# A change to a kernel

A Trainium2 kernel in raw Bass. Each change is traced through the code before it is run; then its result is given, and at the end why.

## The inputs

From the reference program:

~~~python
D_MODEL = 1024
BATCH = 1
SEQ = 256
DEPTH = 1
MEM_TOKENS = 256
EPS = 1e-6
MLA_HEADS = 8
MLA_NOPE = 64
MLA_ROPE = 32
MLA_V = 64
MLA_Q_RANK = 256
MLA_KV_RANK = 128
ROPE_BASE = 10000.0
Q_BLOCK = 128
HY_WIDTH = D_MODEL - MLA_HEADS * MLA_V
HY_ORDER = 2
HY_DIRS = 2
HY_BANDS = 16
HY_EMB = 1 + 2 * HY_BANDS
HY_FFN = 64
HY_TARGET = 1e-2
HY_FAST_PCT = 0.3
HY_SLOW_PCT = 1.5
OFF_Q = 0
OFF_KV = OFF_Q + MLA_Q_RANK
OFF_KR = OFF_KV + MLA_KV_RANK
OFF_HY = OFF_KR + MLA_ROPE
IN_COLS = OFF_HY + 3 * HY_WIDTH
MEM_HEADS = 4
MEM_HEAD_DIM = D_MODEL // MEM_HEADS
N_GROUPS = 4
EXPERTS_PER_GROUP = 8
TOP_K_IN_GROUP = 2
D_EXPERT = 256
D_MIX = D_MODEL
D_LRU = D_MIX // 2
D_ATTN = D_MIX - D_LRU
N_LRU_BLOCKS = 8
LRU_BLOCK = D_LRU // N_LRU_BLOCKS
CONV_WIDTH = 4
LRU_C = 8.0
N_HEADS = 8
HEAD_DIM = D_ATTN // N_HEADS
MOBA_BLOCK = 256
MOBA_TOPK = 3
Q_CHUNK = 32
REL_BUCKETS = 32
REL_MAX_DIST = 128
N_EXPERTS = N_GROUPS * EXPERTS_PER_GROUP
EXPERT_TOPK = 2
MOE_ROWS = 128
N_MOD = 6
def setup_inputs(seed=0):
    out = dict(first_inputs(seed))
    for name, value in second_inputs(seed + 1).items():
        if name != "x":
            out[name + "_2"] = value
    return out
def setup_inputs(seed=0):
    import zlib
    import numpy as np
    out = dict(_drawn_inputs(seed))
    spreads = {}
    factors = {'q_norm_g': 2.975,
     'hy_freq': 5.737,
     'attn_out_g': 3.166,
     'hy_out_g': 2.954,
     'cross_norm_g': 8.0,
     'mem_norm_g': 5.685,
     'ffn_norm_g': 3.702,
     'b_route_group': 7.656,
     'b_route_expert': 4.25,
     'final_norm_g': 20.798,
     'b_ada_2': 3.617,
     'conv_b_2': 8.0,
     'w_gate_a_2': 3.259,
     'b_gate_a_2': 64.0,
     'b_gate_x_2': 23.312,
     'rel_bias_2': 2.814,
     'norm_lru_g_2': 94.589,
     'norm_attn_g_2': 79.118,
     'ln1_b_2': 2.69,
     'b_router_group_2': 38.42,
     'b_router_expert_2': 60.756,
     'ln2_b_2': 2.76}
    for name, (base, spread) in spreads.items():
        noise = np.random.default_rng([zlib.crc32(name.encode()), seed]).standard_normal(out[name].shape)
        drawn = base * np.exp(spread * noise) if base else spread * noise
        out[name] = __import__('jax').numpy.asarray(drawn.astype(out[name].dtype))
    for name, factor in factors.items():
        out[name] = (out[name] * factor).astype(out[name].dtype)
    return out
~~~

## The kernel

This version passes the check below. Parts that the changes do not touch are left out, as marked.

~~~python
import itertools
from contextlib import ExitStack
import concourse.bass as bass
import numpy as np
from concourse import mybir
F32 = mybir.dt.float32
F32R = mybir.dt.float32r
I32 = mybir.dt.int32
ALU = mybir.AluOpType
ACT = mybir.ActivationFunctionType
AXX = mybir.AxisListType.X
P = 128
S = 256
D = 1024
KD = D // P
TT = S // P
# ... lines 17 to 88 left out
    scale = (NOPE + ROPE) ** -0.5
# ... lines 90 to 120 left out
UNITS = [("filt", 2048 + 2048 + 512 + 256 + 256 + 64 + 64), ("lat", KD * LAT), ("hy0", KD * HW), ("hy1", KD * HW), ("hy2", KD * HW),
# ... lines 122 to 150 left out
def _moe_stages(b):
    one = b == 1
    return [(f"rT{b}", 4, *(() if one else ((7, 4, 5, 6),)))] + [("adac8", 1)] * one + [(f"rt{b}", 1, *(() if one else ((4,),))), (f"rl{b}", 1, ((3,), (5,))[b - 1])] + [("adac9", 1)] * one \
        + ([("cnt1", 1)] if one else [("sct2", 4, (0, 1, 2, 3)), ("cnt2", 1, (6,)), ("g2r", 2, (7, 4))]) \
        + [(f"gx{b}", 8, ((3, 4, 5, 6, 7, 0, 1, 2), (4, 5, 6, 7, 4, 5, 6, 7))[b - 1])] \
        + ([("bias", 1, (5,)), ("slots1", 1, (0,)), ("sct1", 4, (1, 2, 3, 4))] if one else [("slots2", 1, (5,))])
STAGES += _moe_stages(1)
STAGES += [("ada10", 1, (1,)), ("ada11", 1, (2,))]
STAGES += [("uT", 4, (3, 4, 5, 6)), ("xl", 2, (7, 0)), ("adac10", 1, (1,)), ("adac11", 1, (2,)), ("aq", 2, (3, 4)),
# ... lines 160 to 179 left out
LAST["ada0"] = LAST["ada1"]
LAST.update({f"win{_i}": (_st, 1) for _i, _st in enumerate(("xl", "yl", "aq", "ak", "av"))})
LAST.update({"wp0": ("wpb1", 0), "wp1": ("wpb1", 1)})
MIX = {(0, 0): ("wpb0", 0), (0, 1): ("wpc0", 0), (1, 0): ("wpb1", 0), (1, 1): ("wpb1", 1)}
SPLIT = ["lat", "hy0", "hy1", "hy2", "mk0", "mk1", "mv0", "mv1", "wo0", "wo1", "mq0", "mq1", "mo0", "mo1",
         "win0", "win2", "win3", "win1", "win4", "wp0", "wp1"]
CHUNKS = KD // 2
PARTS = [(_s, _c) for _s in SPLIT[:-3] for _c in range(CHUNKS)] \
# ... lines 188 to 196 stand in the diff
    for name, w in order:
        if name == tag:
            return n + (w if t is None else t + 1)
        n += w
    raise KeyError(tag)
def two_blocks(nc, A, out):
    ctx = ExitStack()
    with ctx:
# ... lines 205 to 207 left out
        def sem(name):
            if name not in made:
                made[name] = ctx.enter_context(nc.semaphore(name))
            return made[name]
        tab = sb("tab", [P, NTAB])
        col = sb("col", [P, NCOL])
        X = sb("X", [P, TT, D])
        ROW = sb("ROW", [P, TT * D])
# ... lines 216 to 223 left out
        with ExitStack() as again:
# ... lines 225 to 227 left out
            HTf = twice("HT", [P, KD * S])
            XNf = twice("XN", [P, TT * D])
            arena = twice("arena", [P, AR])
        rounded = {t.name: sb(t.name + "_r", shape, F32R)
                   for t, shape in ((ring, [P, RING, SLOT]), (HTf, [P, KD * S]), (XNf, [P, TT * D]), (arena, [P, AR]))}
# ... lines 233 to 236 left out
        HT = three(HTf[:, :], KD)
        XN = three(XNf[:, :], TT)
# ... lines 239 to 267 left out
        still = area(12288, 384)
# ... lines 269 to 278 left out
        QT, KT = three(HTf[:, :], H1), three(XNf[:, :], H1)
        AO, skip = three(ROW[:, 0:1024], TT), three(ROW[:, 1024:2048], ORDER)
# ... lines 281 to 307 left out
        diag2, g2half = three(HTf[:, 0:1024], KD), HTf[:, 1024:1536]
# ... lines 309 to 334 left out
        def full(last, stage, j=0):
# ... lines 336 to 340 left out
        def free(last, stage, j=0):
            last.then_inc(sem(f"bank_free{place(stage, j)[0]}"), 1)
        def ready(eng, stage, j=0):
            b, use = place(stage, j)
            eng.wait_ge(sem(f"bank_free{b}"), use + 1)
# ... lines 346 to 367 left out
        def part_at(name, c):
            cols = (dict(UNITS + UNITS2)[name]) // KD
            u = ring[:, slot(PLACE[name]), :]
            hi = KD * cols + (c % 2) * 2 * cols
            return three(u[:, 2 * c * cols:(2 * c + 2) * cols], 2), three(u[:, hi:hi + 2 * cols], 2)
        def chunks_to(name, c):
            return PARTS.index((name, c)) + 1
        def high(act, name, chunks):
            arrived(act, name)
            for c in chunks:
                if c >= 2:
                    if name in ("wp0", "wp1") and c == 3:
                        got(act, f"wpa{name[2]}", 1)
                    else:
                        act.wait_ge(sem("w_used"), 2 * SPLIT.index(name) + c - 1 - (name == "wp1"))
# ... lines 383 to 386 left out
        def low(dve, name, chunks):
            for c in chunks:
                dve.wait_ge(sem("w_high"), chunks_to(name, c))
                w, h = part_at(name, c)
                nc.vector.tensor_tensor(R(w), w, R(h), ALU.subtract).then_inc(sem("w_low"), 1)
# ... lines 392 to 399 left out
        ssq_f, sum_f, eps_f, dev_f, dev_u, scale_f = [stat(n) for n in (4, 2, 2, 2, 2, 2)]
# ... lines 401 to 404 left out
        mv_ = [three(stat(4), TT) for _ in range(4)]
        rstd_n = [stat(2) for _ in range(4)]
# ... lines 407 to 409 left out
        sum_z, half_z, mean_z, ssq_z = [{at: bn_[at[0]][at[1]][:, q:q + 1] for at in MEANS} for q in (9, 8, 10, 11)]
# ... lines 411 to 432 left out
        fifth_gu, fifth_down = (XNf[:, :], HTf[:, :]), area(KD * SORTED + NPAIR, SLOT - GU)
# ... lines 434 to 437 left out
        def _(sp):
# ... lines 439 to 494 left out
            for t in range(TT):
                sp.dma_start(X[:, t, :], A["x"][t * P:(t + 1) * P, :]).then_inc(sem(f"x_in{t}"), 16)
# ... lines 497 to 522 left out
        def _(pe):
            mm, tr = nc.tensor.matmul, nc.tensor.transpose
            def occupy(stage, j, n, w=ident, x=T("iota")[:, 0:256]):
                b, use = place(stage, j)
                if use:
                    pe.wait_ge(sem(f"bank_free{b}"), use)
                for _ in range(n):
                    mm(bank[b][:, 0:256], w, x, start=True, stop=True)
            def transposed(stage, src, n, ready_sem):
                ps = [take(pe, stage, j) for j in range(n // 2)]
                for t in range(TT):
                    pe.wait_ge(sem("normed"), upto(NORMS, ready_sem, t))
                    for k in range(n):
                        last = tr(ps[k // 2][:, (k % 2) * S + t * P:(k % 2) * S + (t + 1) * P],
                                  src[:, t, k * P:(k + 1) * P], ident)
                        if t == TT - 1 and k % 2:
                            full(last, stage, k // 2)
# ... lines 540 to 549 left out
            def token_out(stage, units, x, x_low, src, banks=((0, 1), (2, 3)), between=lambda c: None):
                for name, js in zip(units, banks):
                    cols = dict(UNITS + UNITS2)[name] // KD
# ... lines 553 to 592 left out
            pe.wait_ge(sem("still"), 1)
# ... lines 594 to 765 left out
            for j in range(4):
                ps = take(pe, "mixT", j)
                src, c = (AO, 2 * j) if j < 2 else (Z, 2 * j - 4)
                for a in range(2):
                    for t in range(TT):
                        pe.wait_ge(sem("normed"), upto(NORMS, "ao_n" if j < 2 else "z_n", t))
# ... lines 772 to 805 left out
            occupy("mo", 0, 2)
# ... lines 807 to 818 left out
            def moe(b):
                if b == 2:
                    occupy("rT2", 0, 18)
                transposed(f"rT{b}", XN, KD, f"xn_r{b}")
# ... lines 823 to 842 left out
                def start_sum(js):
                    for j in js:
                        acc[j] = take(pe, f"sct{b}", j)
                        mm(acc[j][:, :], ident if b == 1 else alpha, X[:, j // 2, (j % 2) * 512:(j % 2 + 1) * 512],
                           start=True, stop=False)
                if b == 2:
                    pe.wait_ge(sem("diag2"), 1)
                    start_sum((0, 1))
                    occupy("cnt2", 0, 2)
                    pe.wait_ge(sem("diag2"), 2)
                    gate_row("g2r", diag2)
                else:
                    occupy("cnt1", 0, 8)
# ... lines 856 to 864 left out
                occupy(f"gx{b}", 0, 6 if b == 1 else 1)
# ... lines 866 to 881 left out
                if b == 1:
                    pe.wait_ge(sem("onehot"), 32)
                    pe.wait_ge(sem("mask_row"), 1)
                    ps = take(pe, "bias")
                    full(mm(ps[0:H1, :], relb[0:BUCKETS + 1, :], oneh[0:BUCKETS + 1, :], start=True, stop=True), "bias")
# ... lines 887 to 889 left out
                if b == 1:
                    occupy("sct1", 2, 3)
# ... lines 892 to 919 left out
                def down(w, hb=hb, d_bank=d_bank):
                    for f in range(2):
                        for half in range(2):
                            o = f * D + half * 512
# ... lines 924 to 943 left out
                def to_tokens(i, end=False):
                    for u in (y_high, y_low):
                        for t in range(TT):
                            for h in range(2):
                                rows = slice(64 * h, 64 * h + 64)
                                last = mm(acc[2 * t + h][:, :], R(onto[b][rows, i, t * P:(t + 1) * P]), R(u[rows, :]),
                                          start=False, stop=end and u is y_low)
                                if end and u is y_low:
# ... lines 952 to 973 left out
                def step(e, r, first=()):
# ... lines 975 to 996 left out
                    if 1 not in first:
                        pe.wait_ge(sem(f"hb{b}"), e)
                        if b == 1 and isinstance(e, int) and e == 1:
                            ready(pe, "bias")
# ... lines 1001 to 1036 left out
                if b == 2:
                    last_to_tokens()
                else:
                    pe.wait_ge(sem("hb1"), last_step + 1)
                    down(down_arrived(last_step, last_step % RING)).then_inc(sem("down_done1"), 1)
                    kept_warm(4)
                    pe.wait_ge(sem("y_low1"), last_step + 1)
                    to_tokens(last_step % 2, True)
# ... lines 1045 to 1053 stand in the diff
            channel_out("aq", ["win2"], HT, low_x, banks_of("uT"))
            pe.wait_ge(sem("gates_w"), 16)
            for j in range(2):
                ready(pe, "xl", j)
            for stage, o in (("ga", 0), ("gx", 4 * P)):
                for j in range(2):
                    ps = take(pe, stage, j)
                    for a in range(2):
                        i = 2 * j + a
                        last = mm(ps[:, a * S:(a + 1) * S], ROW[:, o + i * P:o + (i + 1) * P], xc[:, i, :],
                                  start=True, stop=True)
                    full(last, stage, j)
            channel_out("ak", ["win3"], HT, low_x, banks_of("uT"))
# ... lines 1067 to 1073 left out
            def first_scores(c):
                if c == 1:
# ... lines 1076 to 1079 left out
                    occupy("aT0", 0, 4)
            channel_out("yl", ["win1"], HT, low_x, banks_of("uT"))
            token_out("av", ["win4"], HT, low_x, banks_of("uT"), between=first_scores)
# ... lines 1083 to 1116 left out
            def beside(h):
                if h == 0:
                    occupy("ap0", 0, 2)
# ... lines 1120 to 1126 left out
                elif h in (4, 5):
                    if h == 4:
                        occupy("ap2", 0, 2)
# ... lines 1130 to 1168 left out
        def _(act):
            A_ = nc.scalar.activation
            steps = [0]
            def link(ins):
                steps[0] += 1
                ins.then_inc(sem("act_step"), 1)
                act.wait_ge(sem("act_step"), steps[0])
            squared = [0]
            def square(junk_, src, total):
# ... lines 1178 to 1180 left out
                A_(junk_, src, ACT.Square, accum_out=total).then_inc(sem("squares"), 1)
# ... lines 1182 to 1185 left out
            def channel_evac(stage, dst, n, scale, bias=None, even=0):
                for j in range(even, n, 2):
                    ps = got(act, stage, j)
                    for a in range(2):
                        k = 2 * j + a
                        src = ps[:, a * S:(a + 1) * S]
                        if scale is None:
                            last = A_(dst[:, k, :], src, ACT.Copy)
                        elif bias is None:
                            last = A_(dst[:, k, :], src, ACT.Copy, scale=scale(k))
                        else:
                            last = A_(dst[:, k, :], src, ACT.Identity, scale=scale(k), bias=bias(k))
# ... lines 1198 to 1201 left out
            def hyena_conv(third):
                if third:
                    got(act, f"hyT{third - 1}", 1)
                for j in range(2):
                    ps = got(act, f"hy{third}", j)
                    for a in range(2):
                        i = 4 * third + 2 * j + a
                        A_(conv_t[:, 2 * j + a, :], ps[:, a * S:(a + 1) * S], ACT.Identity,
                           scale=C("hy_conv_w", 12 + i), bias=C("hy_conv_b", i)).then_inc(sem("mid_tap"), 1)
# ... lines 1211 to 1219 left out
            def high_evac(stage, dst, n, scale, bias=None):
                for j in (range(n) if isinstance(n, int) else n):
                    ps = got(act, stage, j)
                    for a in range(2):
                        k = 2 * j + a
                        src = ps[:, a * S:(a + 1) * S]
                        if scale is None:
                            last = A_(R(dst[:, k, :]), src, ACT.Copy)
                        elif bias is None:
                            last = A_(R(dst[:, k, :]), src, ACT.Copy, scale=scale(k))
                        else:
                            last = A_(R(dst[:, k, :]), src, ACT.Identity, scale=scale(k), bias=bias(k))
# ... lines 1232 to 1241 left out
            squares("x", lambda t: X[:, t, :], lambda t: XN[:, t, :], ssq_x,
# ... lines 1243 to 1293 left out
            def mla_exp(h):
                ps = got(act, f"sc{h}")
                act.wait_ge(sem("neg_max"), h + 1)
                for t in range(TT):
                    last = A_(prob[:, h % 2, t, :], ps[:, t * S:(t + 1) * S], ACT.Exp, bias=nmax[:, h, t:t + 1],
                              accum_out=rsum[:, h, t:t + 1])
# ... lines 1300 to 1340 left out
            def half_squares(stage, u, t, sums):
                ready(act, stage, 2 * u + t)
                cols = slice(u * 512, (u + 1) * 512)
                square(XN[:, t, cols], X[:, t, cols], sums[:, 2 * u + t:2 * u + t + 1])
            def deviations(stage, sums, eps, dev, n):
                for t in range(TT):
# ... lines 1347 to 1349 left out
                    A_(dev[:, t:t + 1], sums[:, 2 + t:3 + t], ACT.Sqrt, scale=1.0 / D, bias=eps[:, t:t + 1]
                       ).then_inc(sem("dev"), 1)
# ... lines 1352 to 1357 left out
            link(A_(idle, eps_2, ACT.Sqrt))
# ... lines 1359 to 1373 left out
            for h in range(XH):
# ... lines 1375 to 1378 left out
                for t in range(TT):
                    last = A_(prob[:, h % 2, t, :], ps[:, t * S:(t + 1) * S], ACT.Exp, bias=xmax[:, h, t:t + 1],
                              scale=float(XHD ** -0.5), accum_out=xsum[:, h, t:t + 1])
# ... lines 1382 to 1401 left out
            link(A_(idle, eps_2, ACT.Sqrt))
# ... lines 1403 to 1405 left out
            def moe(b):
# ... lines 1407 to 1413 left out
                A_(R(xn_high[:, 0, :]), XN[:, 0, :], ACT.Copy).then_inc(sem("xn_high"), 1)
                ps = got(act, f"rt{b}")
                free(A_(turned, ps[:, 0:S], ACT.Copy), f"rt{b}")
                A_(R(xn_high[:, 1, :]), XN[:, 1, :], ACT.Copy).then_inc(sem("xn_high"), 1)
# ... lines 1418 to 1430 left out
                for k in range(0, KD, 2):
                    ps = got(act, f"gx{b}", k)
                    if shift is None:
                        last = A_(xsT[:, k, 0:NPAIR], ps[:, :], ACT.Copy, scale=gain(k))
                    else:
                        last = A_(xsT[:, k, 0:NPAIR], ps[:, :], ACT.Identity, scale=gain(k), bias=shift(k))
                    free(last, f"gx{b}", k)
                if b == 1:
                    ps = got(act, "bias")
                    free(A_(brow[0:H1, :], ps[0:H1, :], ACT.Copy), "bias")
                    ready(act, "bias")
# ... lines 1442 to 1493 left out
                        gate_silu().then_inc(sem(f"extra_s{b}"), 1)
                        if b == 1:
                            act.wait_ge(sem("extra_down1"), j + 2)
                        else:
                            act.wait_ge(sem("extra_d2"), j * 3 + 1)
                        high_part(0).then_inc(sem(f"extra_d{b}"), 1)
                link(A_(idle, eps_2, ACT.Sqrt))
                if b == 1:
# ... lines 1502 to 1520 stand in the diff
                act.dma_start(BT[:, :, o:o + nk], bass.AP(bias_rows.tensor, P, [[1, P], [2 * S, H1], [1, nk]])
                              ).then_inc(sem("bias_in"), 16)
            act.wait_ge(sem("mod"), 1)
            for j in range(4):
                ps = got(act, "uT", j)
                for a in range(2):
                    k = 2 * j + a
                    src = ps[:, a * S:(a + 1) * S]
                    last = A_(low_x[:, k, :], src, ACT.Identity, scale=mod[:, 8 + k:9 + k], bias=mod[:, k:k + 1])
# ... lines 1530 to 1534 left out
            for j in range(2):
                ps = got(act, "xl", j)
                for a in range(2):
                    i = 2 * j + a
                    A_(xc[:, i, :], ps[:, a * S:(a + 1) * S], ACT.Identity, scale=C("conv_w_2", 12 + i),
                       bias=C("conv_b_2", i)).then_inc(sem("last_tap"), 1)
            high(act, "win2", (2, 3))
            high(act, "win3", (0, 1))
            for stage, dst, bias in (("ga", rg, "b_gate_a_2"), ("gx", ig, "b_gate_x_2")):
                for j in range(2):
                    ps = got(act, stage, j)
                    for a in range(2):
                        i = 2 * j + a
                        last = A_(dst[:, i, :], ps[:, a * S:(a + 1) * S], ACT.Sigmoid, bias=C(bias, i))
# ... lines 1549 to 1561 left out
            A_(th[:, :, :], th[:, :, :], ACT.Sqrt).then_inc(sem("mult"), 1)
# ... lines 1563 to 1569 left out
            def a_exp(h):
# ... lines 1571 to 1573 left out
                A_(prob2[:, h % 2, 0:P], score[:, 0:P], ACT.Exp, bias=amax[:, h, 0:1],
                   accum_out=asum[:, h, 0:1]).then_inc(sem("a_prob"), 1)
                A_(prob2[:, h % 2, P:P + S], score[:, P:P + S], ACT.Exp, bias=amax[:, h, 1:2],
                   accum_out=asum[:, h, 1:2]).then_inc(sem("a_prob"), 1)
            def attention_out(i):
# ... lines 1579 to 1581 left out
                A_(th[:, i, :], ps[:, 0:S], ACT.Square).then_inc(sem("squared"), 1)
# ... lines 1583 to 1587 left out
            for i in range(4):
                A_(sq[:, i, :], hh[:, i, :], ACT.Square).then_inc(sem("squared"), 1)
            a_exp(1)
            copies("av", [V2[:, t, :] for t in range(TT)])
            for h in range(H1):
# ... lines 1593 to 1604 left out
                if h == 6:
                    high(act, "wp1", (3,))
                    act.wait_ge(sem("zeros"), 1)
                    link(A_(idle, eps_2, ACT.Sqrt))
            attention_out(3)
            ready(act, "ass")
            A_(dev_a, eps_a, ACT.Sqrt).then_inc(sem("dev"), 1)
            def deviation_of(i, t):
                act.wait_ge(sem("moments"), MOMENTS.index((i, t)) + 1)
                A_(dev_n[i][:, t:t + 1], mv_[i][:, t, 1:2], ACT.Sqrt, bias=eps_2).then_inc(sem("dev"), 1)
            junk2 = area(14336, 1024)
            def statistics(i, t):
                act.wait_ge(sem("mean"), MEANS.index((i, t)) + 1)
                link(A_(junk2, X[:, t, :], ACT.Square, bias=mean_z[i, t], accum_out=ssq_z[i, t]))
                A_(dev_n[i][:, t:t + 1], ssq_z[i, t], ACT.Sqrt, scale=1.0 / D, bias=eps_2).then_inc(sem("dev"), 1)
# ... lines 1620 to 1625 left out
            for u in range(2):
                ps = got(act, "sct2", 2 + u)
                A_(behind[:, u, 0:512], ps[:, :], ACT.Copy, accum_out=z[:, u:u + 1]).then_inc(sem("squares"), 1)
            deviation_of(3, 0)
            act.wait_ge(sem("squares"), squared[0] + 2)
            link(A_(z[:, 2:3], z[:, 0:1], ACT.Copy, scale=-1.0 / D))
            A_(mean_z[3, 1], z[:, 1:2], ACT.Identity, scale=-1.0 / D, bias=z[:, 2:3]).then_inc(sem("mean"), 1)
            act.wait_ge(sem("mean"), MEANS.index((3, 1)) + 1)
            for u in range(2):
                ps = got(act, "sct2", 2 + u)
                A_(behind[:, 2 + u, 0:512], ps[:, :], ACT.Square, bias=mean_z[3, 1], accum_out=z[:, 3 + u:4 + u]
                   ).then_inc(sem("squares"), 1)
                act.wait_ge(sem("squares"), squared[0] + 3 + u)
            link(A_(z[:, 5:6], z[:, 3:4], ACT.Identity, scale=1.0 / D, bias=eps_2))
            A_(dev_n[3][:, 1:2], z[:, 4:5], ACT.Sqrt, scale=1.0 / D, bias=z[:, 5:6]).then_inc(sem("dev"), 1)
        @block.vector
        def _(dve):
            V = nc.vector
            V.memset(still, 0.0).then_inc(sem("still"), 1)
            steps = [0]
            def link(ins):
                steps[0] += 1
                ins.then_inc(sem("dve_step"), 1)
                dve.wait_ge(sem("dve_step"), steps[0])
# ... lines 1650 to 1653 left out
            def normalised(tag, src, dst, rstd, done):
                dve.wait_ge(sem("roots"), upto(ROOTS, tag))
                for t in range(TT):
                    V.tensor_scalar(dst(t), src(t), rstd[:, t:t + 1], None, ALU.mult).then_inc(sem("normed"), 1)
                norm_done(done)
            def moments_of(i, t):
                link(V.bn_stats(bn_[i][t][:, 0:6], X[:, t, 0:512]))
                link(V.bn_stats(bn_[i][t][:, 6:12], X[:, t, 512:1024]))
                V.bn_aggr(mv_[i][:, t, :], bn_[i][t][:, :].rearrange("p (a b) -> p a b", a=2)).then_inc(sem("moments"), 1)
            def moments(i):
                for t in range(TT):
                    moments_of(i, t)
            def channel_evac(stage, dst, n, scale, bias=None, even=1):
                for j in range(even, n, 2):
                    ps = got(dve, stage, j)
                    for a in range(2):
                        k = 2 * j + a
                        src = ps[:, a * S:(a + 1) * S]
                        if scale is None:
                            last = V.tensor_copy(dst[:, k, :], src)
                        elif bias is None:
                            last = V.tensor_scalar(dst[:, k, :], src, scale(k), None, ALU.mult)
                        else:
                            last = V.tensor_scalar(dst[:, k, :], src, scale(k), bias(k), ALU.mult, ALU.add)
                    free(last, stage, j)
            x_highs = [0]
            def low_evac(stage, hi, dst, n, scale, bias=None, early=True):
                if not early:
                    got(dve, stage, n - 1)
                for j in (range(n) if isinstance(n, int) else n):
# ... lines 1684 to 1686 left out
                    for a in range(2):
                        k = 2 * j + a
                        src = ps[:, a * S:(a + 1) * S]
                        if scale is None:
                            last = V.tensor_tensor(R(dst[:, k, :]), src, R(hi[:, k, :]), ALU.subtract)
                        elif bias is None:
                            last = V.scalar_tensor_tensor(out=R(dst[:, k, :]), in0=src, scalar=scale(k), in1=R(hi[:, k, :]),
                                                          op0=ALU.mult, op1=ALU.subtract)
                        else:
                            link(V.tensor_scalar(dst[:, k, :], src, scale(k), bias(k), ALU.mult, ALU.add))
                            last = V.tensor_tensor(R(dst[:, k, :]), dst[:, k, :], R(hi[:, k, :]), ALU.subtract)
                    free(last, stage, j)
            def sine_argument(stage, bias, freq):
                ps = got(dve, stage)
                y, n = arg[0:FFN, :], turn[0:FFN, :]
                free(V.tensor_scalar(y, ps[0:FFN, 0:S], C(bias, 0, 1, FFN), freq, ALU.add, ALU.mult), stage)
                ready(dve, stage)
                link(V.tensor_scalar(n, y, float(1 / TWO_PI), MAGIC, ALU.mult, ALU.add))
                link(V.tensor_scalar(n, n, MAGIC, None, ALU.subtract))
# ... lines 1706 to 1709 left out
            def lru_scale():
                dve.wait_ge(sem("lam_one"), 1)
                link(V.tensor_scalar(den, one_y, 1.0, None, ALU.subtract))
# ... lines 1713 to 1753 left out
            def filter_parts(n, ts):
                for t in ts:
# ... lines 1756 to 1768 left out
                    V.tensor_tensor(odd[n][:, t, :], filt_f, filt_b, ALU.subtract).then_inc(sem("parts"), 1)
# ... lines 1770 to 1875 left out
            def residual(stage, units, tag, sums, eps, beside=lambda: None):
                low(dve, units[0], (2, 3))
                low(dve, units[1], (0, 1))
                for j in range(4):
                    if j == 2:
                        low(dve, units[1], (2, 3))
                        dve.wait_ge(sem("squares"), upto(SQUARES, tag, 1))
                        V.tensor_scalar(eps, sums[:, 0:2], 1.0 / D, EPS1, ALU.mult, ALU.add).then_inc(sem("eps"), 1)
# ... lines 1884 to 1888 left out
            def scaled(tag, dev, rstd, done):
                for t in range(TT):
                    dve.wait_ge(sem("dev"), DEVS.index((tag, t)) + 1)
                    link(V.reciprocal(rstd[:, t:t + 1], dev[:, t:t + 1]))
                    V.tensor_scalar(XN[:, t, :], X[:, t, :], rstd[:, t:t + 1], None, ALU.mult).then_inc(sem("normed"), 1)
# ... lines 1894 to 1949 left out
            def moe(b):
# ... lines 1951 to 1956 left out
                def split_low(t):
                    dve.wait_ge(sem("xn_high"), TT * (b - 1) + t + 1)
                    V.tensor_tensor(R(xn_low[:, t, :]), XN[:, t, :], R(xn_high[:, t, :]), ALU.subtract
# ... lines 1960 to 1983 left out
                V.tensor_tensor(m2, i2, m1, ALU.subtract).then_inc(sem("logits"), 1)
                V.tensor_tensor(cand4, lgg, gmx.unsqueeze(2).broadcast_to([P, TT, G]), ALU.subtract
# ... lines 1986 to 1993 left out
                link(V.tensor_tensor(starts, incl, counts, ALU.subtract))
# ... lines 1995 to 2013 left out
                link(V.tensor_tensor(posm, posm, starts.unsqueeze(1).broadcast_to([P, TT, NE]), ALU.subtract))
# ... lines 2015 to 2020 left out
                def sorted_out(k):
                    ps = got(dve, f"gx{b}", k)
                    if shift is None:
# ... lines 2024 to 2054 left out
                def to_slots(e, i, first=False, lists=listed, column=None):
                    if not first:
                        dve.wait_ge(sem(f"to_tokens{b}"), e - 1)
                    V.tensor_copy(cur[:, i, :], lists[:, bass.ds(e if column is None else column, 1), :].rearrange("p e c -> p (e c)")
# ... lines 2059 to 2061 left out
                def gated(i, bank=None):
                    return V.scalar_tensor_tensor(out=y_gated, in0=(d_bank if bank is None else bank)[:, :], scalar=cur[:, i, 1:2], in1=g2half,
                                                  op0=ALU.mult, op1=ALU.mult)
                def y_rest(i):
                    if b == 2:
                        return V.tensor_tensor(R(y_low), y_gated, R(y_high), ALU.subtract)
                    return V.scalar_tensor_tensor(out=R(y_low), in0=d_bank[:, :], scalar=cur[:, i, 1:2], in1=R(y_high),
                                                  op0=ALU.mult, op1=ALU.subtract)
# ... lines 2070 to 2098 left out
                def extra_counts():
# ... lines 2100 to 2103 left out
                    link(V.tensor_tensor(xe1, xi1, x1, ALU.subtract))
                def extra_slots():
# ... lines 2106 to 2108 left out
                    link(V.tensor_tensor(tm, slots, each(xe1), ALU.subtract))
# ... lines 2110 to 2161 left out
                if b == 2:
# ... lines 2163 to 2173 left out
                    V.tensor_tensor(R(y_last_low), y_gated, R(y_last), ALU.subtract).then_inc(sem("y_low2"), 1)
# ... lines 2175 to 2197 left out
                        V.tensor_scalar(R(onto[b][:, xi, :]), iota[:, 0:S], cur[:, xi, 0:1], None, ALU.is_equal)
                        dve.wait_ge(sem(f"extra_s{b}"), j + 1)
                        times_up(hb_x[b]).then_inc(sem(f"extra_h{b}"), 1)
                        if b == 2:
                            dve.wait_ge(sem("extra_down2"), j + 2)
                            gated(xi).then_inc(sem("extra_d2"), 1)
                        dve.wait_ge(sem(f"extra_d{b}"), j * (b + 1) + b)
                        y_rest(xi).then_inc(sem(f"extra_d{b}"), 1)
# ... lines 2206 to 2240 stand in the diff
            for j in range(4):
                x_highs[0] += 1
                dve.wait_ge(sem("x_high"), x_highs[0])
                pair = slice(2 * j, 2 * j + 2)
                link(V.tensor_copy(R(HT[:, pair, :]), low_x[:, pair, :]))
                free(V.tensor_tensor(R(low_x[:, pair, :]), low_x[:, pair, :], R(HT[:, pair, :]), ALU.subtract), "uT", j)
                if j == 0:
                    low(dve, "win0", (1,))
            V.tensor_tensor(diag1, idb, mod[:, 16:24].unsqueeze(2).broadcast_to([P, KD, P]), ALU.mult
                            ).then_inc(sem("diag1"), 1)
            dve.wait_ge(sem("dev"), DEVS.index("f") + 1)
# ... lines 2252 to 2254 left out
            for j in range(2):
                ps = got(dve, "xl", j)
# ... lines 2257 to 2268 left out
                free(last, "xl", j)
# ... lines 2270 to 2287 left out
            dve.wait_ge(sem("mult"), 1)
# ... lines 2289 to 2312 left out
            def a_norm(h):
                dve.wait_ge(sem("a_prob"), TT * (h + 1))
                link(V.reciprocal(ainv[:, h, :], asum[:, h, :]))
                for t, cols in enumerate((slice(0, P), slice(P, P + S))):
                    p = prob2[:, h % 2, cols]
                    V.tensor_scalar(p, p, ainv[:, h, t:t + 1], None, ALU.mult).then_inc(sem("a_norm"), 1)
            def attention_low(i):
# ... lines 2320 to 2322 left out
                free(V.scalar_tensor_tensor(out=R(ao_low[:, i, :]), in0=ps[:, 0:S], scalar=C("norm_attn_g_2", i),
                                            in1=R(aoT[:, i, :]), op0=ALU.mult, op1=ALU.subtract), f"ap{i}")
            mix = [gy[:, 2 * t:2 * t + 2, :].rearrange("p a b -> p (a b)") for t in range(TT)]
            def wp_lru(u, ts):
                cols = slice(u * 512, (u + 1) * 512)
                for t in ts:
                    ps = got(dve, f"wpa{u}", t)
                    link(V.scalar_tensor_tensor(out=mix[t], in0=ps[:, :], scalar=rstd_a[:, 2 + t:3 + t],
                                                in1=g1row[:, cols], op0=ALU.mult, op1=ALU.mult))
                    x = X[:, t, cols]
# ... lines 2333 to 2336 left out
            def wp_attention(t):
                for u in range(2):
                    x = X[:, t, u * 512:(u + 1) * 512]
                    ps = got(dve, *MIX[t, u])
                    free(V.scalar_tensor_tensor(out=x, in0=ps[:, :], scalar=rstd_a[:, t:t + 1], in1=x,
                                                op0=ALU.mult, op1=ALU.add, accum_out=(sum_z, half_z)[u][1, t]), *MIX[t, u])
                for u in range(2):
                    ready(dve, *MIX[t, u])
                V.tensor_scalar(mean_z[1, t], sum_z[1, t], half_z[1, t], -1.0 / D, ALU.add, ALU.mult).then_inc(sem("mean"), 1)
# ... lines 2346 to 2352 left out
            for i in range(4):
                last = V.scalar_tensor_tensor(out=R(lo_low[:, i, :]), in0=hh[:, i, :], scalar=C("norm_lru_g_2", i),
                                              in1=R(loT[:, i, :]), op0=ALU.mult, op1=ALU.subtract)
# ... lines 2356 to 2406 left out
            dve.wait_ge(sem("dev"), DEVS.index("a") + 1)
            link(V.reciprocal(rstd_a[:, 0:2], dev_a))
            def root(i, t):
                dve.wait_ge(sem("dev"), DEVS.index((i, t)) + 1)
                link(V.reciprocal(rstd_n[i][:, t:t + 1], dev_n[i][:, t:t + 1]))
            def mid_norm(t):
                dve.wait_ge(sem("rows"), 48)
                dve.wait_ge(sem("mean"), MEANS.index((1, t)) + 1)
                link(V.scalar_tensor_tensor(out=XN[:, t, :], in0=X[:, t, :], scalar=mean_z[1, t],
                                            in1=ROW[:, 0:1024], op0=ALU.add, op1=ALU.mult))
                root(1, t)
                V.scalar_tensor_tensor(out=X[:, t, :], in0=XN[:, t, :], scalar=rstd_n[1][:, t:t + 1],
                                       in1=ROW[:, 1024:2048], op0=ALU.mult, op1=ALU.add, accum_out=sum_z[2, t]
                                       ).then_inc(sem("x_mid"), 1)
                dve.wait_ge(sem("x_mid"), t + 1)
                V.tensor_scalar(mean_z[2, t], sum_z[2, t], -1.0 / D, None, ALU.mult).then_inc(sem("mean"), 1)
# ... lines 2423 to 2426 left out
            for t in range(TT):
                root(2, t)
                V.tensor_scalar(XN[:, t, :], X[:, t, :], mean_z[2, t], rstd_n[2][:, t:t + 1], ALU.add, ALU.mult
                                ).then_inc(sem("normed"), 1)
# ... lines 2431 to 2433 left out
            def last_norm(t, mean, sub):
                for u in range(2):
                    ps = got(dve, "sct2", 2 * t + u)
                    cols = slice(u * 512, (u + 1) * 512)
                    link(V.scalar_tensor_tensor(out=X[:, t, cols], in0=ps[:, :], scalar=mean,
                                                in1=ROW[:, cols], op0=sub, op1=ALU.mult))
                root(3, t)
                for u in range(2):
                    cols = slice(u * 512, (u + 1) * 512)
                    V.scalar_tensor_tensor(out=X[:, t, cols], in0=X[:, t, cols], scalar=rstd_n[3][:, t:t + 1],
                                           in1=ROW[:, 1024 + u * 512:1536 + u * 512], op0=ALU.mult, op1=ALU.add
# ... lines 2445 to 2448 left out
            V.bn_aggr(mv_[3][:, 0, :], bn_[3][0][:, :].rearrange("p (a b) -> p a b", a=2)).then_inc(sem("moments"), 1)
            dve.wait_ge(sem("moments"), MOMENTS.index((3, 0)) + 1)
            last_norm(0, mv_[3][:, 0, 0:1], ALU.subtract)
            dve.wait_ge(sem("mean"), MEANS.index((3, 1)) + 1)
            dve.wait_ge(sem("dev"), DEVS.index((3, 1)) + 1)
            last_norm(1, mean_z[3, 1], ALU.add)
        @block.gpsimd
        def _(pool):
            G_ = nc.gpsimd
            steps = [0]
            def link(ins):
                steps[0] += 1
                ins.then_inc(sem("pool_step"), 1)
                pool.wait_ge(sem("pool_step"), steps[0])
# ... lines 2463 to 2486 left out
            root(["x"], ssq_x, rstd_x, D, EPS1, "x")
# ... lines 2488 to 2502 left out
            root(["m"], ssq_m, rstd_m, D, EPS1, "m")
            root(["ao"], ssq_o[:, 0:2], rstd_o[:, 0:2], HW, EPS1, "ao")
            root(["z"], ssq_o[:, 2:4], rstd_o[:, 2:4], HW, EPS1, "z")
            for j in range(2):
                ready(pool, "mixT", j)
            broadcast_row(ROW[:, 0:1024], "final_norm_g", D, "rows")
            got(pool, "rt1")
            pool.dma_start(oneh, A["onehot"]).then_inc(sem("onehot"), 16)
            pool.dma_start(relb[0:BUCKETS, :], A["rel_bias_2"]).then_inc(sem("onehot"), 16)
            G_.memset(relb[BUCKETS:BUCKETS + 1, :], NEG).then_inc(sem("mask_row"), 1)
            pool.wait_ge(sem("mask_row"), 1)
            pool.wait_ge(sem("moments"), TT)
            pool.dma_start(ROW[:, 0:1024], A["gates_w"]).then_inc(sem("gates_w"), 16)
            for j in range(2):
                got(pool, "gx", j)
            broadcast_row(ROW[:, 0:1024], "ln1_g_2", D, "rows")
            broadcast_row(ROW[:, 1024:2048], "ln1_b_2", D, "rows")
            ready(pool, "lss")
            root([], ssq_a[:, 2:4], rstd_a[:, 2:4], HW, EPS2, "lru")
            pool.wait_ge(sem("x_mid"), TT)
            broadcast_row(ROW[:, 0:1024], "ln2_g_2", D, "rows")
            broadcast_row(ROW[:, 1024:2048], "ln2_b_2", D, "rows")
def _ktiles(w):
# ... lines 2526 to 2531 left out
def _experts(gate, up, down):
# ... lines 2533 to 2537 left out
    out[:, :, KD * 512:] = down.reshape(n, FE // P, P, D).transpose(0, 2, 1, 3).reshape(n, P, -1)
    return out
def _arrays(i):
# ... lines 2541 to 2545 left out
    cols = []
    for name, w in COLS:
        v = g[name]
        if name in ("hy_b1", "hy_b2", "hy_freq"):
            cols.append(_padded(v.reshape(w, FFN).T))
        else:
            cols.append(v.reshape(w, P).T)
    a["col"] = np.concatenate(cols, 1)
# ... lines 2554 to 2565 left out
    for name, key in (("mk", None), ("mv", None), ("wo", "w_out"), ("mq", "w_mq"), ("mo", "w_mo"), ("wp", "w_out_2")):
        w = g["w_mkv"][0][:, :D] if name == "mk" else g["w_mkv"][0][:, D:] if name == "mv" else g[key][0]
# ... lines 2568 to 2583 left out
    a["experts"] = _experts(g["w_gate"][0].reshape(NE, D, FE), g["w_up"][0].reshape(NE, D, FE),
                            g["w_down"][0].reshape(NE, FE, D))
    a["experts_2"] = _experts(g["w1_2"][0], g["w3_2"][0], g["w2_2"][0])
    return {k: np.ascontiguousarray(v) for k, v in a.items()}
def kernel(**inputs):
# ... lines 2589 to 2594 left out
    out = nc.dram_tensor("out", (S, D), F32, kind="ExternalOutput").ap()
    two_blocks(nc, aps, out)
    r = run(nc, [arrays], core_ids=[0])
    return r.results[0]["out"].reshape(1, S, D)
~~~

## The check

Each version is built for the chip and then run in the instruction-level simulator with its race detector on. The run must end, and the outputs must be finite and agree with the reference within bounds. A version can fail by a data race, a semaphore race, a deadlock, NaN or inf, wrong values, a read of memory that it has not written, or a refusal by the build. The simulator fills memory that was never written with NaN and refuses most reads of bytes that still belong to an earlier tile. The race detector takes semaphore waits and drains, with what follows from them, as order. Queue order serves between TensorE's matmuls and transposes, except in the row-tile case below; on another engine it does not order a compute instruction's write after an earlier compute instruction's read, whatever the distance. It also counts as data races, when nothing orders them, two engines on one PSUM bank and 32-partition quadrant, reads included; two matmuls from different row tiles of one tiling mode into one bank and quadrant; and two Pool instructions in which different Q7 cores both read or both write the same 16 partitions, the cores being counted from each operand's start partition. A wait on an engine's compute instruction covers its earlier compute instructions. Most reads of SBUF or PSUM bytes last written under another tensor's name are refused, padding included.

## Change 1, to the kernel above

~~~diff
--- before.py
+++ after.py
@@ -188,9 +188,9 @@
     + [(_s, _c) for _s, _c0 in (("win4", 0), ("wp0", 0), ("win4", 2), ("wp1", 0), ("wp0", 2), ("wp1", 2)) for _c in (_c0, _c0 + 1)]
 SQUARES = [("x", 2), ("l", 4), ("m", 2), ("ao", 2), ("z", 2), ("c", 4), ("r", 4), ("f", 4)]
 ROOTS = [(_t, 1) for _t in ("x", "lq", "lkv", "m", "ao", "z", "lru")]
-MOMENTS = [(0, 0), (0, 1), (3, 0)]
+MOMENTS = [(0, 1), (3, 0)]
 DEVS = [("c", 0), ("c", 1), ("r", 0), ("r", 1), (0, 0), (0, 1), "f", "a", (1, 0), (1, 1), (2, 0), (2, 1), (3, 0), (3, 1)]
-MEANS = [(1, 0), (1, 1), (2, 0), (2, 1), (3, 1)]
+MEANS = [(0, 0), (1, 0), (1, 1), (2, 0), (2, 1), (3, 1)]
 NORMS = [(_t, 2) for _t in ("xn_x", "xn_m", "ao_n", "z_n", "xn_c", "xn_r1", "xn_u", "xn_r2")]
 def upto(order, tag, t=None):
     n = 0
@@ -1045,9 +1045,8 @@
             moe(1)
             occupy("xl", 0, 4)
             ada(10)
+            transposed("uT", XN, KD, "xn_u")
             ada(11)
-            transposed("uT", XN, KD, "xn_u")
-            occupy("xl", 0, 4)
             channel_out("xl", ["win0"], HT, low_x, banks_of("uT"))
             ada_col(10)
             ada_col(11)
@@ -1502,19 +1501,19 @@
                     act.wait_ge(sem("to_tokens1"), n + NE - 1)
                     weigh(NE - 1, (NE - 1) % 2)
             moe(1)
-            def deviation(t):
-                act.wait_ge(sem("moments"), t + 1)
-                ready(act, "sct1", 2 * t + 1)
-                A_(dev_u[:, t:t + 1], mv_[0][:, t, 1:2], ACT.Sqrt, bias=eps_f[:, t:t + 1]).then_inc(sem("dev"), 1)
             for j in range(4):
                 ps = got(act, "sct1", j)
                 if j % 2:
                     act.wait_ge(sem("f_gain"), j)
                 square(HTf[:, 1536:2048], ps[:, :], ssq_f[:, j:j + 1])
-                if j == 2:
-                    deviation(0)
+            act.wait_ge(sem("mean"), MEANS.index((0, 0)) + 1)
+            link(A_(HTf[:, 0:1024], X[:, 0, :], ACT.Square, bias=mean_z[0, 0], accum_out=ssq_z[0, 0]))
+            ready(act, "sct1", 1)
+            A_(dev_u[:, 0:1], ssq_z[0, 0], ACT.Sqrt, scale=1.0 / D, bias=eps_f[:, 0:1]).then_inc(sem("dev"), 1)
+            act.wait_ge(sem("moments"), MOMENTS.index((0, 1)) + 1)
+            ready(act, "sct1", 3)
+            A_(dev_u[:, 1:2], mv_[0][:, 1, 1:2], ACT.Sqrt, bias=eps_f[:, 1:2]).then_inc(sem("dev"), 1)
             high(act, "win0", (0, 1))
-            deviation(1)
             A_(dev_f, eps_f, ACT.Sqrt, scale=float(1 / (EPS2 * ALPHA ** 2))).then_inc(sem("dev"), 1)
             act.wait_ge(sem("bias_out"), 16)
             for o, nk in ((0, S), (S, P)):
@@ -2206,35 +2205,41 @@
                 if b == 1:
                     low_part(last_step, last_step % 2)
             moe(1)
-            def gained(j):
+            def gained(j, total=None):
                 ps = got(dve, "sct1", j)
                 if j % 2 == 0:
                     dve.wait_ge(sem("squares"), upto(SQUARES, "f", j))
                 cols = slice((j % 2) * 512, (j % 2 + 1) * 512)
-                V.tensor_tensor(X[:, j // 2, cols], ps[:, :], ROW[:, cols], ALU.mult).then_inc(sem("f_gain"), 1)
-            def gained_moments(t):
-                dve.wait_ge(sem("f_gain"), 2 * t + 2)
-                moments_of(0, t)
+                if total is None:
+                    last = V.tensor_tensor(X[:, j // 2, cols], ps[:, :], ROW[:, cols], ALU.mult)
+                else:
+                    last = V.scalar_tensor_tensor(out=X[:, j // 2, cols], in0=ps[:, :], scalar=1.0, in1=ROW[:, cols],
+                                                  op0=ALU.mult, op1=ALU.mult, accum_out=total)
+                last.then_inc(sem("f_gain"), 1)
+            def residual_eps(t):
                 dve.wait_ge(sem("squares"), upto(SQUARES, "f", 2 * t + 1))
                 free(V.tensor_tensor(sum_f[:, t:t + 1], ssq_f[:, 2 * t:2 * t + 1], ssq_f[:, 2 * t + 1:2 * t + 2], ALU.add),
                      "sct1", 2 * t)
                 ready(dve, "sct1", 2 * t)
                 free(V.tensor_scalar(eps_f[:, t:t + 1], sum_f[:, t:t + 1], EPS2 / D, EPS2 * EPS1, ALU.mult, ALU.add),
                      "sct1", 2 * t + 1)
-            def block2_start(t):
+            def block2_start(t, mean, sub):
                 dve.wait_ge(sem("dev"), DEVS.index((0, t)) + 1)
                 link(V.reciprocal(rstd_n[0][:, t:t + 1], dev_u[:, t:t + 1]))
-                V.tensor_scalar(XN[:, t, :], X[:, t, :], mv_[0][:, t, 0:1], rstd_n[0][:, t:t + 1],
-                                ALU.subtract, ALU.mult).then_inc(sem("normed"), 1)
+                V.tensor_scalar(XN[:, t, :], X[:, t, :], mean, rstd_n[0][:, t:t + 1], sub, ALU.mult).then_inc(sem("normed"), 1)
             dve.wait_ge(sem("rows"), 16)
-            gained(1)
-            gained(0)
-            gained_moments(0)
+            gained(1, half_z[0, 0])
+            gained(0, sum_z[0, 0])
+            dve.wait_ge(sem("f_gain"), 2)
+            V.tensor_scalar(mean_z[0, 0], sum_z[0, 0], half_z[0, 0], -1.0 / D, ALU.add, ALU.mult).then_inc(sem("mean"), 1)
             gained(3)
-            block2_start(0)
             gained(2)
-            gained_moments(1)
-            block2_start(1)
+            residual_eps(0)
+            dve.wait_ge(sem("f_gain"), 4)
+            moments_of(0, 1)
+            residual_eps(1)
+            block2_start(0, mean_z[0, 0], ALU.add)
+            block2_start(1, mv_[0][:, 1, 0:1], ALU.subtract)
             norm_done("xn_u")
             low(dve, "win0", (0,))
             idb = ident.unsqueeze(1).broadcast_to([P, KD, P])
~~~

### Trace

1. Diff inventory, in order.
 - Tables: `MOMENTS` goes from three entries to `[(0, 1), (3, 0)]`; `MEANS` gains `(0, 0)` in front. Touches the counts of semaphores `moments` and `mean`, and adds a `(0, 0)` key to `sum_z`, `half_z`, `mean_z`, `ssq_z`.
 - TensorE: `transposed("uT", ...)` moves ahead of `ada(11)`; one `occupy("xl", 0, 4)` goes.
 - ScalarE: `deviation` removed; row 0 gets a Square with bias and `accum_out`, junk in `HTf[:, 0:1024]`, then a Sqrt; row 1 keeps the bn path with a table index.
 - VectorE: `gained` may take `total`; `gained_moments` splits into `residual_eps` and an explicit `moments_of(0, 1)`; `block2_start` takes mean and operation; call order changes.
 - GpSimd: no hunk.

2. Statistics tiles. `sum_z[0,0]` is column 9 of `bn_[0][0]`, `half_z` 8, `mean_z` 10, `ssq_z` 11. Do bn_stats overwrite them? `bn_stats` for (0, 0) is gone, and `moments_of(0, 1)` writes `bn_[0][1]`. The columns are written by DVE (9, 8, 10) and ACT (11) before they are read. Distinct columns, closed.

3. VectorE order in trips. gained(1) raises `f_gain` to 1, gained(0) to 2, and `dve.wait_ge(sem("f_gain"), 2)` covers both accumulator outputs before `mean_z` is formed. The following gained(3) makes 3, gained(2) makes 4, and the wait for 4 precedes `moments_of(0, 1)`, which reads X row 1. The value is -(sum+half)/1024, so `ALU.add` in `block2_start(0, ...)` is the right sign. The ACT Square with that bias sums (x-mean)^2, and scale 1/D plus eps matches the variance form.

4. PSUM collisions among `sct1` banks 1, 2, 3, 4. ACT squares j=0 while DVE reads j=1: different banks. DVE gained(0) waits for the f count of square 0. ACT square 1 waits for `f_gain` 1, which is gained(1). ACT square 2 has no gain wait, and DVE then reads j=3. ACT square 3 waits for `f_gain` 3, which gained(3) supplies; gained(2) waits for square 2. No bank is read by both at once.

5. Can ACT and DVE wait on each other here? ACT square 3 needs `f_gain` 3, and DVE reaches it needing only squares up to 0. `residual_eps(1)` needs all four squares and nothing of `dev`. ACT then waits for `mean` 1, already raised, and for the eps frees. DVE's `block2_start(0)` waits for the (0, 0) `dev`, issued by ACT after `ready(act, "sct1", 1)`. No cycle. Each `sct1` bank is still freed once: 2t by `sum_f`, 2t+1 by `eps_f`.

6. The new junk write to `HTf[:, 0:1024]`. Earlier TensorE readers: `got(act, "sct1", j)` waits on matmuls issued after them, and matmuls complete in program order by the Trainium skill's TensorE page. Earlier DVE accesses are covered by the `mean` wait. Later `HT` writers on DVE follow `x_high`, raised by ACT after the linked Square. Closed.

7. TensorE move. `ada11` sits in bank 2 and `uT` in banks 3 to 6, so no bank changes its order of uses. `uT` waits for `normed`, from `block2_start`, which does not need `ada(11)`. The removed `occupy` was only extra matmuls into the `xl` bank ahead of its real use; `ada` and `channel_out` bodies are left out, but nothing printed ties them to it.

8. Renumbered waits. `mean`: users print `MEANS.index(...) + 1`; (1,0) becomes 2 with one more earlier increment, and (3,1) becomes 6. Consistent.
 `moments`: increments now are `moments_of(0, 1)` making 1, and the `bn_aggr` for (3, 0) making 2. ACT waits `MOMENTS.index((0, 1)) + 1` = 1; the final DVE wait `MOMENTS.index((3, 0)) + 1` = 2. Does any wait use a literal? GpSimd has `pool.wait_ge(sem("moments"), TT)` with TT = S // P = 2, and no hunk touches it.

9. Before the change, 2 was reached by (0, 0) and (0, 1), the point at which ROW was no longer read by `gained`. Now `moments` stays at 1 after `moments_of(0, 1)`. The second increment is the `bn_aggr` on `mv_[3][:, 0, :]`, near the end of the VectorE stream. Could another call raise it? The old table had three entries, matched by the two block-start moments plus (3, 0), and its last wait expected exactly 3 after them. No additional producer fits.

10. Following the Pool. It stops at that wait, ahead of `pool.dma_start(ROW[:, 0:1024], A["gates_w"]).then_inc(sem("gates_w"), 16)`. TensorE, after `channel_out("aq", ...)`, executes `pe.wait_ge(sem("gates_w"), 16)`: the value is 0 and only that DMA raises it. So `ga`, `gx` and all later matmuls never issue.
 VectorE cannot reach (3, 0) either: `mid_norm` comes before it and waits `rows` for 48. `rows` stands at 16 from `final_norm_g`; the other 32 come from the `ln1_g_2` and `ln1_b_2` broadcasts, both behind the blocked Pool wait.
 The cycle is Pool waits for `moments` 2, VectorE waits for `rows` 48, which Pool must issue; TensorE is stuck beside them on `gates_w`.

11. Weighing. The arithmetic, bank sharing and accumulator order of the rewritten row-0 path close in steps 2 to 6. The unchanged literal `TT` on GpSimd against a shortened `MOMENTS` is a cycle on every schedule, met once block 2 reaches its gates. No earlier race was found. The forecast is that the run stops without ending.

Verdict before the run: it deadlocks (chance of passing: 3 in 100).

### Result

The version deadlocked.

~~~text
DeadlockException: Deadlock detected!
simulate(): machine quiescent with 17 timeline(s) still parked — deadlock:
  core 0 I-287: parked on SemWait { wait: SyncWait { sync_type: semaphore, id: 123, ant_name: Some("bank_full2"), wait_mode: sem_ge_imm, wait_value: Some(24), wait_reg: None }, receive_overhead_ns: 0 }
  core 0 I-3178: parked on SemWait { wait: SyncWait { sync_type: semaphore, id: 175, ant_name: Some("gates_w"), wait_mode: sem_ge_imm, wait_value: Some(16), wait_reg: None }, receive_overhead_ns: 12 }
  core 0 I-5001: parked on SemWait { wait: SyncWait { sync_type: semaphore, id: 113, ant_name: Some("bank_full5"), wait_mode: sem_ge_imm, wait_value: Some(23), wait_reg: None }, receive_overhead_ns: 8 }
  core 0 I-6735: parked on SemWait { wait: SyncWait { sync_type: semaphore, id: 199, ant_name: Some("w_high"), wait_mode: sem_ge_imm, wait_value: Some(67), wait_reg: None }, receive_overhead_ns: 7 }
[cut]
~~~

## Trying a fix

Steps 8 to 10 found it: the parked `gates_w` wait for 16 follows from GpSimd's literal `TT` on `moments`, which `MOMENTS` now leaves at 1. The repair can name entry `(0, 1)`, behind all four `gained` reads of ROW. Printed `mean` waits already use the table.

~~~diff
--- before.py
+++ after.py
@@ -2517,5 +2517,5 @@
             G_.memset(relb[BUCKETS:BUCKETS + 1, :], NEG).then_inc(sem("mask_row"), 1)
             pool.wait_ge(sem("mask_row"), 1)
-            pool.wait_ge(sem("moments"), TT)
+            pool.wait_ge(sem("moments"), MOMENTS.index((0, 1)) + 1)
             pool.dma_start(ROW[:, 0:1024], A["gates_w"]).then_inc(sem("gates_w"), 16)
             for j in range(2):
~~~

Count 1 is raised by `moments_of(0, 1)`, issued after VectorE has waited for `f_gain` 4, so every read of ROW by `gained` is finished before the gates land there. The later `(3, 0)` increment follows the `rows` wait in `mid_norm`, so it is ordered after this wait. The cycle is gone. What remains is the risk of a race or a stale count in block 2 that the stop hid, since some users of the statistics tiles are left out. Chance of passing: 86 in 100.

The patched version passed the check.

The pass confirms that the run now ends with right values. The `moments` wait is the only line that differs from the version that deadlocked, and the patched version was not run on a chip. The patch cures the fault and keeps all of the change. The wait also covers the statistics of `moments_of(0, 1)`, which read `X` and not `ROW`. A wait on GpSimd for `f_gain` at 4 would name the `gained` reads themselves.

## Why change 1 failed

The deciding rule comes from the code: the increments that make up an awaited count must not depend on anything that follows the wait. Before the change, the moments of rows 0 and 1 each raised `moments` once at block start, so the literal `TT` happened to match. A chip would hang too, since the Trainium skill's page on debugging hangs lists unsatisfiable semaphore waits as a cause. No chip run is shown.

The trace in hindsight. The forecast was right. Steps 8 and 9 decided it: the count drops from 2 to 1 at block start against an unchanged `TT` of 2.

Step 10 is right about the TensorE stop on `gates_w` and false in "VectorE waits for `rows` 48". In the printed order `dve.wait_ge(sem("mult"), 1)` comes before `mid_norm`, and `mult` needs ScalarE's gates from the `ga` and `gx` matmuls. VectorE therefore stops at `mult` 1 or earlier, and TensorE is a link of the cycle, not "stuck beside them". The messages agree: they show a wait for `w_high` 67, and in the printed code the waits on `w_high` stand in VectorE's `low`.

Step 6 rests on left-out lines for the raising of `x_high`, and step 7 on the `ada` and `channel_out` bodies. The patched version keeps the row-0 statistics, the bank sharing and the moved `transposed`, and its pass settles those doubts for the check. The trace named no second fault, and the run showed none.

To carry over. When a change removes increments of a semaphore or shortens the table that numbers them, look on every engine for waits on that semaphore whose count is not looked up in the table, such as a literal, `TT` or `t + 1`, including engines the diff does not touch. For each, check that the remaining early increments still reach the count before anything that depends on the waiter.
